# Q/K head transposition in the QKV phase moved from TensorE to VectorE block transposes with a DRAM round trip

A Trainium2 kernel in raw Bass, reviewed for correctness before it was run.

## The reference

~~~python
import math
import jax, jax.numpy as jnp
from jax import lax
import numpy as np
D_MODEL = 2048
BATCH = 1
SEQ = 256
DEPTH = 1
HEAD_DIM = 128
A_Q_HEADS = 8
A_KV_HEADS = 2
A_WINDOW = 128
A_BLOCK = 128
B_HEADS = 8
GRID_W = 64
B_WIN_R = 8
B_WIN_C = 16
B_QBLK_R = 8
B_QBLK_C = 16
D_FF = 5632
MACARON_W = 0.5
RMS_EPS = 1e-6
NEG_INF = -1e30
A_Q_W = A_Q_HEADS * HEAD_DIM
A_KV_W = A_KV_HEADS * HEAD_DIM
B_W = B_HEADS * HEAD_DIM
IN_PROJ_W = A_Q_W + 2 * A_KV_W + 3 * B_W + 2 * D_MODEL
kernel_name = "hybrid_window_gqa_natten2d_macaron"
def rms_norm(x, g):
    xf = x.astype(jnp.float32)
    y = xf * lax.rsqrt(jnp.mean(xf * xf, axis=-1, keepdims=True) + RMS_EPS)
    return (y * g.astype(jnp.float32)).astype(x.dtype)
def swiglu_ffn(x, w_in, w_out):
    g, u = jnp.split(x @ w_in, 2, axis=-1)
    return (jax.nn.silu(g) * u) @ w_out
def alibi_slopes(n_heads):
    return np.array([2.0 ** (-8.0 * (i + 1) / n_heads) for i in range(n_heads)], dtype=np.float32)
def windowed_gqa(q, k, v, sink):
    b, s, hq, d = q.shape
    hkv = k.shape[2]
    grp = hq // hkv
    nb = s // A_BLOCK
    nshift = 1 + 2 * (A_WINDOW // A_BLOCK)
    span = nshift * A_BLOCK
    pad = ((0, 0), (A_WINDOW, A_WINDOW), (0, 0), (0, 0))
    kp = jnp.pad(k, pad)
    vp = jnp.pad(v, pad)
    kb = jnp.concatenate([kp[:, j * A_BLOCK: j * A_BLOCK + s].reshape(b, nb, A_BLOCK, hkv, d)
                          for j in range(nshift)], axis=2)
    vb = jnp.concatenate([vp[:, j * A_BLOCK: j * A_BLOCK + s].reshape(b, nb, A_BLOCK, hkv, d)
                          for j in range(nshift)], axis=2)
    qb = q.reshape(b, nb, A_BLOCK, hkv, grp, d)
    scores = jnp.einsum('bnqkgd,bnskd->bnkgqs', qb, kb).astype(jnp.float32) * (d ** -0.5)
    a = np.arange(A_BLOCK)[:, None]
    jj = np.arange(span)[None, :]
    absd = np.abs(a + A_WINDOW - jj).astype(np.float32)
    key_pos = np.arange(nb)[:, None, None] * A_BLOCK - A_WINDOW + jj[None]
    valid = (absd[None] <= A_WINDOW) & (key_pos >= 0) & (key_pos < s)
    slopes = alibi_slopes(hq).reshape(hkv, grp, 1, 1)
    bias = jnp.asarray(-slopes * absd[None, None])
    logits = jnp.where(jnp.asarray(valid)[None, :, None, None], scores + bias[None, None], NEG_INF)
    sink_l = jnp.broadcast_to(sink.astype(jnp.float32).reshape(1, 1, hkv, grp, 1, 1),
                              logits.shape[:-1] + (1,))
    p = jax.nn.softmax(jnp.concatenate([logits, sink_l], axis=-1), axis=-1)[..., :-1]
    out = jnp.einsum('bnkgqs,bnskd->bnqkgd', p.astype(v.dtype), vb)
    return out.reshape(b, s, hq * d)
def neighbourhood_attention_2d(q, k, v, rpb):
    b, s, h, d = q.shape
    rows = s // GRID_W
    kr = min(B_WIN_R, rows)
    kc = min(B_WIN_C, GRID_W)
    qr = math.gcd(rows, B_QBLK_R)
    qc = math.gcd(GRID_W, B_QBLK_C)
    lr = min(qr + kr - 1, rows)
    lc = min(qc + kc - 1, GRID_W)
    nrb = rows // qr
    ncb = GRID_W // qc
    rs = np.clip(np.arange(rows) - kr // 2, 0, rows - kr)
    cs = np.clip(np.arange(GRID_W) - kc // 2, 0, GRID_W - kc)
    key_rows = np.minimum(rs[::qr], rows - lr)[:, None] + np.arange(lr)
    key_cols = np.minimum(cs[::qc], GRID_W - lc)[:, None] + np.arange(lc)
    q_rows = np.arange(nrb)[:, None] * qr + np.arange(qr)
    q_cols = np.arange(ncb)[:, None] * qc + np.arange(qc)
    dr = key_rows[:, None, :] - q_rows[:, :, None]
    dc = key_cols[:, None, :] - q_cols[:, :, None]
    rstart = rs[q_rows][:, :, None]
    cstart = cs[q_cols][:, :, None]
    vr = (key_rows[:, None, :] >= rstart) & (key_rows[:, None, :] < rstart + kr)
    vc = (key_cols[:, None, :] >= cstart) & (key_cols[:, None, :] < cstart + kc)
    full = (nrb, ncb, qr, qc, lr, lc)
    valid = (vr[:, None, :, None, :, None] & vc[None, :, None, :, None, :]).reshape(nrb, ncb, qr * qc, lr * lc)
    ridx = np.broadcast_to(np.clip(dr + B_WIN_R - 1, 0, 2 * B_WIN_R - 2)[:, None, :, None, :, None], full)
    cidx = np.broadcast_to(np.clip(dc + B_WIN_C - 1, 0, 2 * B_WIN_C - 2)[None, :, None, :, None, :], full)
    ridx = ridx.reshape(nrb, ncb, qr * qc, lr * lc)
    cidx = cidx.reshape(nrb, ncb, qr * qc, lr * lc)
    bias = rpb.astype(jnp.float32)[:, ridx, cidx].transpose(1, 2, 0, 3, 4)
    def gather_blocks(t):
        t5 = t.reshape(b, rows, GRID_W, h, d)
        tr = jnp.take(t5, key_rows.reshape(-1), axis=1).reshape(b, nrb, lr, GRID_W, h, d)
        tb = jnp.take(tr, key_cols.reshape(-1), axis=3).reshape(b, nrb, lr, ncb, lc, h, d)
        return tb.transpose(0, 1, 3, 2, 4, 5, 6).reshape(b, nrb, ncb, lr * lc, h, d)
    qg = q.reshape(b, nrb, qr, ncb, qc, h, d).transpose(0, 1, 3, 2, 4, 5, 6).reshape(b, nrb, ncb, qr * qc, h, d)
    kg = gather_blocks(k)
    vg = gather_blocks(v)
    scores = jnp.einsum('bijqhd,bijkhd->bijhqk', qg, kg).astype(jnp.float32) * (d ** -0.5)
    logits = jnp.where(jnp.asarray(valid)[None, :, :, None], scores + bias[None], NEG_INF)
    p = jax.nn.softmax(logits, axis=-1)
    out = jnp.einsum('bijhqk,bijkhd->bijqhd', p.astype(v.dtype), vg)
    out = out.reshape(b, nrb, ncb, qr, qc, h * d).transpose(0, 1, 3, 2, 4, 5)
    return out.reshape(b, s, h * d)
def hybrid_mixer(u, w_in, b_gate, sink_a, rpb_b, w_up_a, w_up_b, w_out):
    b, s, _ = u.shape
    cuts = np.cumsum([A_Q_W, A_KV_W, A_KV_W, B_W, B_W, B_W, D_MODEL]).tolist()
    qa, ka, va, qb, kb, vb, ga, gb = jnp.split(u @ w_in, cuts, axis=-1)
    bga, bgb = jnp.split(b_gate, 2)
    ya = windowed_gqa(qa.reshape(b, s, A_Q_HEADS, HEAD_DIM),
                      ka.reshape(b, s, A_KV_HEADS, HEAD_DIM),
                      va.reshape(b, s, A_KV_HEADS, HEAD_DIM), sink_a) @ w_up_a
    yb = neighbourhood_attention_2d(qb.reshape(b, s, B_HEADS, HEAD_DIM),
                                    kb.reshape(b, s, B_HEADS, HEAD_DIM),
                                    vb.reshape(b, s, B_HEADS, HEAD_DIM), rpb_b) @ w_up_b
    m = jax.nn.sigmoid(ga + bga) * ya + jax.nn.sigmoid(gb + bgb) * yb
    return m @ w_out
def setup_inputs(seed: int = 0) -> dict:
    key = jax.random.key(seed)
    ks = jax.random.split(key, 20)
    f32 = jnp.float32
    def w(k, shape, fan_in):
        return jax.random.normal(k, shape, f32) * (fan_in ** -0.5)
    def gain(k):
        return 1.0 + 0.05 * jax.random.normal(k, (DEPTH, D_MODEL), f32)
    return {
        "x": jax.random.normal(ks[0], (BATCH, SEQ, D_MODEL), f32),
        "ffn1_pre_g": gain(ks[1]),
        "ffn1_w_in": w(ks[2], (DEPTH, D_MODEL, 2 * D_FF), D_MODEL),
        "ffn1_w_out": w(ks[3], (DEPTH, D_FF, D_MODEL), D_FF),
        "ffn1_post_g": gain(ks[4]),
        "mix_pre_g": gain(ks[5]),
        "w_in": w(ks[6], (DEPTH, D_MODEL, IN_PROJ_W), D_MODEL),
        "b_gate": 0.01 * jax.random.normal(ks[7], (DEPTH, 2 * D_MODEL), f32),
        "sink_a": jax.random.normal(ks[8], (DEPTH, A_Q_HEADS), f32),
        "rpb_b": 0.02 * jax.random.normal(ks[9], (DEPTH, B_HEADS, 2 * B_WIN_R - 1, 2 * B_WIN_C - 1), f32),
        "w_up_a": w(ks[10], (DEPTH, A_Q_W, D_MODEL), A_Q_W),
        "w_up_b": w(ks[11], (DEPTH, B_W, D_MODEL), B_W),
        "w_out": w(ks[12], (DEPTH, D_MODEL, D_MODEL), D_MODEL),
        "mix_post_g": gain(ks[13]),
        "ffn2_pre_g": gain(ks[14]),
        "ffn2_w_in": w(ks[15], (DEPTH, D_MODEL, 2 * D_FF), D_MODEL),
        "ffn2_w_out": w(ks[16], (DEPTH, D_FF, D_MODEL), D_FF),
        "ffn2_post_g": gain(ks[17]),
    }
def reference(x, ffn1_pre_g, ffn1_w_in, ffn1_w_out, ffn1_post_g, mix_pre_g, w_in, b_gate, sink_a,
              rpb_b, w_up_a, w_up_b, w_out, mix_post_g, ffn2_pre_g, ffn2_w_in, ffn2_w_out, ffn2_post_g):
    h = x
    for l in range(DEPTH):
        f1 = swiglu_ffn(rms_norm(h, ffn1_pre_g[l]), ffn1_w_in[l], ffn1_w_out[l])
        h = h + MACARON_W * rms_norm(f1, ffn1_post_g[l])
        mix = hybrid_mixer(rms_norm(h, mix_pre_g[l]), w_in[l], b_gate[l], sink_a[l], rpb_b[l],
                           w_up_a[l], w_up_b[l], w_out[l])
        h = h + rms_norm(mix, mix_post_g[l])
        f2 = swiglu_ffn(rms_norm(h, ffn2_pre_g[l]), ffn2_w_in[l], ffn2_w_out[l])
        h = h + MACARON_W * rms_norm(f2, ffn2_post_g[l])
    return h
_drawn_inputs = setup_inputs
def setup_inputs(seed=0):
    import zlib
    import numpy as np
    out = dict(_drawn_inputs(seed))
    spreads = {}
    factors = {'b_gate': 8.0, 'rpb_b': 6.602, 'ffn2_post_g': 3.582}
    for name, (base, spread) in spreads.items():
        noise = np.random.default_rng([zlib.crc32(name.encode()), seed]).standard_normal(out[name].shape)
        drawn = base * np.exp(spread * noise) if base else spread * noise
        out[name] = __import__('jax').numpy.asarray(drawn.astype(out[name].dtype))
    for name, factor in factors.items():
        out[name] = (out[name] * factor).astype(out[name].dtype)
    return out
~~~

## The kernel before

This version passed the check below.

Parts that the change does not touch are left out, as marked.

~~~python
import concourse.bass as bass
from concourse import mybir
import numpy as np
F32 = mybir.dt.float32
F32R = mybir.dt.float32r
ALU = mybir.AluOpType
ACT = mybir.ActivationFunctionType
AX = mybir.AxisListType
P = 128
SEQ = 256
TT = SEQ // P
D = 2048
DC = D // P
DFF = 5632
FC = DFF // P
NB = 512
QK_BLOCKS = 9
GATE_BLOCKS = 2 * D // NB
A_Q, A_KV, B_H = 8, 2, 8
HD = 128
SCALE = HD ** -0.5
GRID_W, ROWS = 64, SEQ // 64
RPB_C = 31
RPB_USED = 2 * ROWS - 1
PADW = 2 * GRID_W - 1
EPS = 1e-6
RAW = 4
WS = 8
SKEW = 8
UNITS = 24
RPB_FIRST = 32
RPB_EVERY = 36
WARM = 16
FFN_IN_BLOCKS = 2 * DFF // NB
OUT_BLOCKS = D // NB
C_F1IN = 0
C_F1OUT = C_F1IN + FFN_IN_BLOCKS * DC
C_QKV = C_F1OUT + OUT_BLOCKS * FC
C_GATE = C_QKV + QK_BLOCKS * DC
C_UP = C_GATE + GATE_BLOCKS * DC
C_WOUT = C_UP + OUT_BLOCKS * 2 * A_Q
C_F2IN = C_WOUT + OUT_BLOCKS * DC
C_F2OUT = C_F2IN + FFN_IN_BLOCKS * DC
C_END = C_F2OUT + OUT_BLOCKS * FC
B_F1IN = 0
B_F1OUT = B_F1IN + FFN_IN_BLOCKS
B_QKV = B_F1OUT + OUT_BLOCKS
B_GATE = B_QKV + QK_BLOCKS
B_UP = B_GATE + GATE_BLOCKS
B_WOUT = B_UP + 2 * OUT_BLOCKS
B_F2IN = B_WOUT + OUT_BLOCKS
B_F2OUT = B_F2IN + FFN_IN_BLOCKS
B_END = B_F2OUT + OUT_BLOCKS
M_F1 = 0
M_MIX = FFN_IN_BLOCKS // 2
M_F2 = M_MIX + OUT_BLOCKS
Z_F1 = 0
Z_MIX = FFN_IN_BLOCKS // 2
Z_F2 = Z_MIX + OUT_BLOCKS - 1
QK_HEADS = [(0, 4), (4, 4), (8, 2), (10, 4), (14, 4), (18, 4), (22, 4)]
SLOPES = [2.0 ** (-8.0 * (i + 1) / A_Q) for i in range(A_Q)]
def freed_before(b):
    return b // 2 * TT
def chunks_through(b):
    for first_b, first_c, chunks in ((B_F2OUT, C_F2OUT, FC), (B_F2IN, C_F2IN, DC), (B_WOUT, C_WOUT, DC), (B_UP, C_UP, 8),
                                     (B_QKV, C_QKV, DC), (B_F1OUT, C_F1OUT, FC), (B_F1IN, C_F1IN, DC)):
        if b >= first_b:
            return first_c + (b - first_b + 1) * chunks
def in_second_ring(c):
    return any(n - WS <= c < n or n + WS <= c < n + 2 * WS for n in (C_QKV, C_F2IN))
def slots_of(c):
    return 2 * WS if any(n - WS <= c < n + 2 * WS for n in (C_QKV, C_F2IN)) else WS
def roots_through(norm, t=0):
    return norm + norm // 2 + 1 + (t if norm % 2 else 0)
def unit_tile(u):
    if u < 2 * SKEW:
        return u % SKEW, range(u // SKEW, u // SKEW + 1)
    return u - SKEW, range(TT)
def layer_kernel(nc, x, ffn1_pre_g, ffn1_w_in, ffn1_w_out, ffn1_post_g, mix_pre_g, w_in, b_gate,
# ... lines 80 to 83 left out
    with ctx:
# ... lines 85 to 93 left out
        XH, _ = place("XH", [P, DC, SEQ], F32R)
        XL, o_xl = place("XL", [P, DC, SEQ], F32R)
        MH, o_m = place("MH", [P, FC, SEQ], F32R)
        ML, _ = place("ML", [P, FC, SEQ], F32R)
        raw, _ = place("raw", [P, RAW, 2, NB], F32)
        WH, _ = place("WH", [P, WS, NB], F32R)
        WL, _ = place("WL", [P, WS, NB], F32R)
# ... lines 101 to 117 left out
        QT, _ = place("QT", [P, 26, SEQ], F32, o); o += 26 * SEQ * 4
        V, _ = place("V", [P, TT, 10 * HD], F32, o); o += TT * 10 * HD * 4
# ... lines 120 to 122 left out
        YH, _ = place("YH", [P, 8, 2, SEQ], F32R, o); o += 8 * 2 * SEQ * 4
# ... lines 124 to 128 left out
        EH, _ = place("EH", [P, WS, NB], F32R, o_m)
        EL, _ = place("EL", [P, WS, NB], F32R, o_m + FC * SEQ * 4)
# ... lines 131 to 136 left out
        Z, _ = place("Z", [P, TT, NB], F32, o_yl + 4096)
        Y, _ = place("Y", [P, TT, NB], F32, o_yl + 8192)
        Zmix, _ = place("Zmix", [P, TT, NB], F32, o_m)
        Ymix, _ = place("Ymix", [P, TT, NB], F32, o_m + 4096)
        zscr = nc.dram_tensor("turned_blocks", [TT * P * NB], F32)
        rscr = nc.dram_tensor("rpb_padded", [B_H * RPB_USED * GRID_W * PADW], F32)
        acc = ctx.enter_context(nc.psum_tensor("acc", [P, 4, NB], F32))
        tp = ctx.enter_context(nc.psum_tensor("tp", [P, 4, NB], F32))
        def weight_hi(c):
            return (EH if in_second_ring(c) else WH)[:, c % WS, :]
        def weight_lo(c):
            return (EL if in_second_ring(c) else WL)[:, c % WS, :]
        def turned(u):
            return tp[:, u % 4, 0:len(unit_tile(u)[1]) * P]
        def unit_of(x, u):
            c, tiles = unit_tile(u)
            return x[:, c, tiles[0] * P:(tiles[-1] + 1) * P]
        def sem(name):
            return ctx.enter_context(nc.semaphore(name))
        xT_landed = [sem(f"xT_landed{i}") for i in range(OUT_BLOCKS)]
        x_landed = [sem(f"x_landed{i}") for i in range(OUT_BLOCKS)]
        raw_landed = [sem(f"raw_landed{i}") for i in range(RAW)]
        gain_landed, sink_landed, post_gain_landed, gate_bias_landed, masks_landed = map(
            sem, ["gain_landed", "sink_landed", "post_gain_landed", "gate_bias_landed", "masks_landed"])
        rpb_landed = [sem(f"rpb_landed{i}") for i in range(B_H)]
        ident_ready, consts_ready, gain_ready, bias_ready = map(
            sem, ["ident_ready", "consts_ready", "gain_ready", "bias_ready"])
        pad_zeroed, pad_landed, pad_stored = map(sem, ["pad_zeroed", "pad_landed", "pad_stored"])
        hi_ready, lo_ready, chunk_done = sem("hi_ready"), sem("lo_ready"), sem("chunk_done")
        half_done = sem("half_done")
        acc_freed = [sem("acc_freed0"), sem("acc_freed1")]
        h_ready, xt_turned, xt_hi, xt_lo = map(sem, ["h_ready", "xt_turned", "xt_hi", "xt_lo"])
        squares_ready, ms_ready, rstd_ready = map(sem, ["squares_ready", "ms_ready", "rstd_ready"])
        m_ready, mt_turned, mt_hi, mt_lo = map(sem, ["m_ready", "mt_turned", "mt_hi", "mt_lo"])
        blocks_turned, blocks_stored, blocks_landed = map(sem, ["blocks_turned", "blocks_stored", "blocks_landed"])
        qt_turned, qt_act, qt_dve = map(sem, ["qt_turned", "qt_act", "qt_dve"])
        scores_done, logits_ready, nmax_ready, exp_ready, prob_ready = map(
            sem, ["scores_done", "logits_ready", "nmax_ready", "exp_ready", "prob_ready"])
        prob_turned, probT_ready, y_done, y_hi, y_lo = map(
            sem, ["prob_turned", "probT_ready", "y_done", "y_hi", "y_lo"])
        sig_ready = sem("sig_ready")
        dve_step = sem("dve_step")
        stored = sem("stored")
        W1I, W1O, WIN, WOUT = ffn1_w_in[0], ffn1_w_out[0], w_in[0], w_out[0]
        W2I, W2O, UPA, UPB = ffn2_w_in[0], ffn2_w_out[0], w_up_a[0], w_up_b[0]
        x_tiles = x.rearrange("b (t p) d -> p (b t) d", p=P)
        out_tiles = out.rearrange("b (t p) d -> p (b t) d", p=P)
        block = ctx.enter_context(nc.Block())
        @block.sync
        def _(sp):
# ... lines 187 to 189 left out
            def fetch_blocks(y, units, di):
                sp.wait_ge(blocks_stored, 16 * units + 16 * di)
                for j in range(4):
                    src = bass.AP(zscr, j * P, [[NB, 32], [32 * NB, TT * 4], [1, P]])
                    sp.dma_start(y[32 * j:32 * j + 32, :, :].rearrange("p t (i f) -> p (t i) f", i=4), src).then_inc(blocks_landed, 16)
            def load(chunk, weights, chunks, col, more=0, units=None, di=0, at=0, z=Z, y=Y):
                for k in range(0, chunks, 2):
                    if units is not None and k == at:
# ... lines 198 to 205 left out
            def ffn(c_in, c_out, wi, wo, z0, begun=0):
                if not begun:
                    load(c_in, wi, DC, 0)
                    begun = DC
                last = DFF // NB - 1
                load(c_in + begun, wi[(begun - DC) * P:, :], 2 * DC - begun, DFF)
                load(c_in + 2 * DC, wi, DC, NB)
                with sp.Fori(1, last) as i:
                    load(c_in + DC, wi, DC, i * NB + DFF, i * (2 * DC), z0, i)
                    load(c_in + 2 * DC, wi, DC, i * NB + NB, i * (2 * DC))
                load(c_out - DC, wi, DC, 2 * DFF - NB, 0, z0 + last)
                for b in range(OUT_BLOCKS):
                    if b == 0:
                        load(c_out, wo, FC, 0, 0, z0 + last + 1, 0, 16)
                    else:
                        load(c_out + b * FC, wo, FC, b * NB)
            sp.dma_start(gainsT[:, :], pre_gains).then_inc(gain_landed, 16)
            for j in range(OUT_BLOCKS):
                sp.dma_start(xT[:, 4 * j:4 * j + 4, :], x_turned[:, 4 * j:4 * j + 4, :]).then_inc(xT_landed[j], 16)
                load(C_F1IN + 2 * j, W1I[2 * j * P:, :], 2, 0)
            load(C_F1IN + 8, W1I[8 * P:, :], 4, 0)
            for j in range(2):
                sp.dma_start(h[:, :, j * NB:(j + 1) * NB], x_tiles[:, :, j * NB:(j + 1) * NB]).then_inc(x_landed[j], 16)
                load(C_F1IN + 12 + 2 * j, W1I[(12 + 2 * j) * P:, :], 2, 0)
            for j in range(2, 4):
                sp.dma_start(h[:, :, j * NB:(j + 1) * NB], x_tiles[:, :, j * NB:(j + 1) * NB]).then_inc(x_landed[j], 16)
                load(C_F1IN + DC + 2 * j - 4, W1I[(2 * j - 4) * P:, :], 2, DFF)
            ffn(C_F1IN, C_F1OUT, W1I, W1O, Z_F1, DC + 4)
            for b in range(QK_BLOCKS + GATE_BLOCKS):
                load(C_QKV + b * DC, WIN, DC, b * NB)
            for u in range(OUT_BLOCKS):
                if u < 2:
                    load(C_UP + u * 16, UPA, 8, u * NB)
                else:
                    load(C_UP + u * 16, UPA, 8, u * NB, 0, Z_MIX + u - 1, 0, 0, Zmix, Ymix)
                load(C_UP + u * 16 + 8, UPB, 8, u * NB)
            load(C_WOUT, WOUT, DC, 0, 0, Z_F2, 0, 0, Zmix, Ymix)
            for b in range(1, OUT_BLOCKS):
                load(C_WOUT + b * DC, WOUT, DC, b * NB)
            ffn(C_F2IN, C_F2OUT, W2I, W2O, Z_F2)
            for t in range(TT):
                for j in range(OUT_BLOCKS):
# ... lines 248 to 251 left out
        def _(pool):
            pool.memset(ident[:, :], 0.0).then_inc(ident_ready, 1)
            pool.wait_ge(ident_ready, 1)
            pool.affine_select(out=ident[:, :], in_=ident[:, :], compare_op=ALU.not_equal, fill=1.0, base=0,
                               pattern=[[-1, P]], channel_multiplier=1).then_inc(ident_ready, 1)
            pool.dma_start(sink[:, :], sink_a.broadcast_to([P, A_Q])).then_inc(sink_landed, 16)
# ... lines 258 to 280 left out
            for t in range(TT):
                inverse_root_of(1, t)
            pool.wait_ge(chunk_done, C_QKV)
            pool.dma_start(distA[:, :, :], alibi_dist.rearrange("(t p) k -> p t k", p=P)).then_inc(masks_landed, 16)
            pool.dma_start(maskB[:, :, :], natten_mask.rearrange("(t p) k -> p t k", p=P)).then_inc(masks_landed, 16)
            inverse_root(2)
            for hd in range(B_H):
                for r in range(ROWS):
                    pool.wait_ge(chunk_done, C_QKV + hd * DC + 12 + 4 * r)
                    half = slice((r % 2) * GRID_W, (r % 2 + 1) * GRID_W)
                    first = (hd * RPB_USED + ROWS - 1 - r) * GRID_W * PADW + GRID_W - 1
# ... lines 292 to 311 left out
        def _(act):
            def split_hi(c, more=0):
                if c % 2 == 0:
                    act.wait_ge(raw_landed[c // 2 % RAW], 16 * (c // 2 // RAW + 1) + more * (16 // (2 * RAW)))
                if c >= WS:
                    act.wait_ge(chunk_done, c - slots_of(c) + 1 + more)
                act.activation(weight_hi(c), raw[:, c // 2 % RAW, c % 2, :], ACT.Copy).then_inc(hi_ready, 1)
            def first_hi(c):
                act.wait_ge(xT_landed[c // 4], 16)
                act.activation(XH[:, c, :], xT[:, c, :], ACT.Copy, scale=gainT[:, c:c + 1]).then_inc(xt_hi, 1)
            def normed_hi(n, u):
                c = unit_tile(u)[0]
# ... lines 324 to 338 left out
            def silu_gate(b, norm, z_before=None, di=0):
# ... lines 340 to 343 left out
                for t in range(TT):
                    act.activation(tmp[:, t, :], acc[:, 2 * (b % 2) + t, :], ACT.Silu,
                                   scale=rstd[:, norm, t:t + 1]).then_inc(acc_freed[b % 2], 1)
            def turned_hi(dst, first):
                act.wait_ge(mt_turned, 2)
                for t in range(TT):
                    act.activation(dst[:, first:first + 4, t * P:(t + 1) * P],
                                   tp[:, t, :].rearrange("p (a b) -> p a b", a=4), ACT.Copy).then_inc(mt_hi, 1)
            def fetched_hi(y, z, dst, first, di=0):
                act.wait_ge(blocks_landed, 64 * (z + 1) + 64 * di)
                for t in range(TT):
                    act.activation(dst[:, bass.ds(first, 4), t * P:(t + 1) * P].rearrange("p a (i s) -> p a i s", i=4),
                                   y[:, t, :].rearrange("p (i a s) -> p a i s", i=4, a=4), ACT.Copy).then_inc(mt_hi, 1)
            def out_squares(b, norm, j):
                act.wait_ge(chunk_done, chunks_through(b))
# ... lines 359 to 396 left out
            def ffn(c_in, c_out, b_in, b_out, z0, norm, n):
# ... lines 398 to 403 left out
                for c in range(DC):
                    split_hi(c_in + DC + c)
                    if n == 0 and c < 6:
                        h_square(0, c // TT + 1, c % TT)
                    if c == (14 if n == 0 else 8):
                        silu_gate(b_in, norm)
                for c in range(DC):
# ... lines 411 to 423 left out
                    if c == 5:
                        fetched_hi(Y, z0 + last - 1, MH, 4 * last - 4)
                    if c == 8:
                        silu_gate(b_out - 2, norm, z0 + last)
                for b in range(OUT_BLOCKS):
                    for c in range(FC):
                        split_hi(c_out + b * FC + c)
                        if b == 0 and c == 22:
                            fetched_hi(Y, z0 + last, MH, 4 * last)
                        if b and c == 8:
                            out_squares(b_out + b - 1, norm + 1, b - 1)
            def copy_qt(q, first, k):
                act.wait_ge(qt_turned, q + 1)
                act.activation(QT[:, first:first + k, 0:P], tp[:, 2, 0:k * P].rearrange("p (a b) -> p a b", a=k),
                               ACT.Copy).then_inc(qt_act, 1)
            def exps(n, hd, a_head):
                act.wait_ge(nmax_ready, n + 1)
                if a_head:
                    act.activation(esink[:, n, :], nmax[:, n, :], ACT.Exp, bias=sink[:, hd:hd + 1]).then_inc(exp_ready, 1)
                for t in range(TT):
                    act.activation(prob[n % 2][:, t, :], prob[n % 2][:, t, :], ACT.Exp, bias=nmax[:, n, t:t + 1],
                                   accum_out=psum_[:, n, t:t + 1]).then_inc(exp_ready, 1)
            def copy_probT(n):
                act.wait_ge(prob_turned, n + 1)
                if n:
                    act.wait_ge(y_done, n)
                act.activation(probT[:, :, :], tp[:, 1, :].rearrange("p (a b) -> p a b", a=TT),
                               ACT.Copy).then_inc(probT_ready, 1)
            def split_y_hi(n, hd, a):
                act.wait_ge(y_done, n + 1)
                act.activation(YH[:, hd, a, :], tp[:, 2, 0:SEQ], ACT.Copy).then_inc(y_hi, 1)
            def finish_heads(c, g):
                if c == 2:
# ... lines 457 to 460 left out
            def sigmoids(u):
                for side in range(2):
                    b = B_GATE + side * OUT_BLOCKS + u
                    act.wait_ge(acc_freed[b % 2], freed_before(b) + TT)
                    for t in range(TT):
                        g = gates[:, t, side * D + u * NB:side * D + (u + 1) * NB]
                        act.activation(g, g, ACT.Sigmoid).then_inc(sig_ready, 1)
            act.wait_ge(ident_ready, 2)
            act.activation(neghalf[:, :], ident[:, 0:TT], ACT.Copy, scale=0.0, bias=-0.5).then_inc(consts_ready, 1)
            act.wait_ge(mt_lo, 1)
            ffn(C_F1IN, C_F1OUT, B_F1IN, B_F1OUT, Z_F1, 0, 0)
            enter(1, C_QKV, B_QKV - 1)
            for b in range(1, QK_BLOCKS):
                for c in range(DC):
                    split_hi(C_QKV + b * DC + c)
                    if c == 12 and b - 1 < len(QK_HEADS):
                        copy_qt(b - 1, *QK_HEADS[b - 1])
            act.wait_ge(sink_landed, 16)
            for g in range(GATE_BLOCKS):
                for c in range(DC):
                    split_hi(C_GATE + g * DC + c)
                    if g:
                        finish_heads(c, g - 1)
                    if c == 9:
                        exps(2 * g, g, False)
                    if c == 11:
                        exps(2 * g + 1, g, True)
                    if c == 15:
                        copy_probT(2 * g)
            for u in range(OUT_BLOCKS):
                for c in range(16):
# ... lines 492 to 496 left out
                    if u >= 2 and c == 5:
                        fetched_hi(Ymix, Z_MIX + u - 2, XH, 4 * (u - 2))
            for b in range(OUT_BLOCKS):
                for c in range(DC):
# ... lines 501 to 512 left out
        def _(dve):
# ... lines 514 to 539 left out
            def gate_times_up(b, norm, di=0):
                dve.wait_ge(chunk_done, chunks_through(b) + 2 * DC * di)
                dve.wait_ge(acc_freed[(b - 1) % 2], freed_before(b - 1) + TT + 2 * di)
                dve.wait_ge(rstd_ready, roots_through(norm))
                for t in range(TT):
                    dve.scalar_tensor_tensor(out=tmp[:, t, :], in0=acc[:, 2 * (b % 2) + t, :],
                                             scalar=rstd[:, norm, t:t + 1], in1=tmp[:, t, :],
                                             op0=ALU.mult, op1=ALU.mult).then_inc(acc_freed[b % 2], 1)
                dve.wait_ge(acc_freed[b % 2], freed_before(b) + TT + 2 * di)
                turn_blocks(Z)
            def turn_blocks(z):
                for t in range(TT):
                    dve.transpose(z[:, t, :].rearrange("p (j a s) -> p a j s", j=4, a=4),
                                  tmp[:, t, :].rearrange("p (a j s) -> p a j s", a=4, j=4)).then_inc(blocks_turned, 1)
            def fetched_lo(y, j, hi, lo, first, di=0):
                for t in range(TT):
                    dve.wait_ge(mt_hi, TT * j + t + 1 + TT * di)
                    dve.tensor_tensor(lo[:, bass.ds(first, 4), t * P:(t + 1) * P].rearrange("p a (i s) -> p a i s", i=4),
                                      y[:, t, :].rearrange("p (i a s) -> p a i s", i=4, a=4),
                                      hi[:, bass.ds(first, 4), t * P:(t + 1) * P].bitcast(F32).rearrange("p a (i s) -> p a i s", i=4),
                                      ALU.subtract).then_inc(mt_lo, 1)
            def turned_lo(j, hi, lo, first):
                for t in range(TT):
                    dve.wait_ge(mt_hi, TT * j + t + 1)
# ... lines 564 to 567 left out
            def times_post_gain(b, n, j, gp, weight, t):
                dve.wait_ge(post_gain_landed, 16 * (n + 1))
                dve.wait_ge(squares_ready, TT * OUT_BLOCKS * (2 * n + 1) + TT * j + t + 1)
                dve.scalar_tensor_tensor(out=fg[:, t, j * NB:(j + 1) * NB], in0=acc[:, 2 * (b % 2) + t, :],
                                         scalar=weight, in1=gp[:, j * NB:(j + 1) * NB],
                                         op0=ALU.mult, op1=ALU.mult).then_inc(acc_freed[b % 2], 1)
            def block_times_post_gain(b, n, j, gp, weight):
                dve.wait_ge(chunk_done, chunks_through(b))
# ... lines 576 to 583 left out
            def scaled(b_last, n, t):
                dve.wait_ge(acc_freed[(b_last - 1) % 2], freed_before(b_last - 1) + TT)
                dve.wait_ge(acc_freed[b_last % 2], freed_before(b_last) + t + 1)
                dve.wait_ge(rstd_ready, roots_through(2 * n + 1, t))
            def update_h(n, t, j):
# ... lines 589 to 629 left out
            def ffn(c_in, c_out, b_in, b_out, m0, norm, n):
                if n == 0:
# ... lines 632 to 634 left out
                    for c in range(DC):
                        split_lo(c_in + DC + c)
                        if c == 8:
                            dve.wait_ge(squares_ready, TT * OUT_BLOCKS)
                            mean_square(0)
                else:
                    for c in range(DC):
                        split_lo(c_in + DC + c)
# ... lines 643 to 662 left out
                        split_lo(c_out + b * FC + c)
                        if b == 0 and c == 8:
                            gate_times_up(b_out - 1, norm)
                        if b == 0 and c == 22:
                            fetched_lo(Y, m0 + last, MH, ML, 4 * last)
                        if b and c == 8:
                            block_times_post_gain(b_out + b - 1, n, b - 1, gp_ffn, 0.5)
            def read_qkv(q):
                b = B_QKV + q
                dve.wait_ge(chunk_done, chunks_through(b))
                if q == 0:
                    dve.wait_ge(rstd_ready, roots_through(2))
                else:
                    dve.wait_ge(qt_turned, min(q, len(QK_HEADS)))
                for t in range(TT):
                    a, r = acc[:, 2 * (b % 2) + t, :], rstd[:, 2, t:t + 1]
                    if q in (0, 1, 3, 4):
                        dve.tensor_scalar(tmp[:, t, :], a, r, SCALE, ALU.mult, ALU.mult).then_inc(acc_freed[b % 2], 1)
                    elif q in (5, 6):
                        dve.tensor_scalar(tmp[:, t, :], a, r, None, ALU.mult).then_inc(acc_freed[b % 2], 1)
                    elif q == 2:
                        half = A_KV * HD
                        dve.tensor_scalar(tmp[:, t, 0:half], a[:, 0:half], r, None, ALU.mult)
                        dve.tensor_scalar(V[:, t, 0:half], a[:, half:2 * half], r, None, ALU.mult).then_inc(acc_freed[b % 2], 1)
                    else:
                        v0 = A_KV * HD + (q - 7) * NB
                        dve.tensor_scalar(V[:, t, v0:v0 + NB], a, r, None, ALU.mult).then_inc(acc_freed[b % 2], 1)
            def mask_bias(hd):
                dve.wait_ge(masks_landed, 32)
                dve.wait_ge(rpb_landed[hd], 16 * ROWS)
                dve.tensor_tensor(biasB[:, hd, :, :], biasB[:, hd, :, :], maskB[:, :, :], ALU.add).then_inc(bias_ready, 1)
            def copy_qt(q, first, k):
                dve.wait_ge(qt_turned, q + 1)
                dve.tensor_copy(QT[:, first:first + k, P:2 * P],
                                tp[:, 3, 0:k * P].rearrange("p (a b) -> p a b", a=k)).then_inc(qt_dve, 1)
            def read_gate(g):
                b = B_GATE + g
                dve.wait_ge(chunk_done, chunks_through(b))
                dve.wait_ge(gate_bias_landed, 16 * TT * (g + 1))
                for t in range(TT):
                    o = gates[:, t, g * NB:(g + 1) * NB]
                    dve.scalar_tensor_tensor(out=o, in0=acc[:, 2 * (b % 2) + t, :], scalar=rstd[:, 2, t:t + 1], in1=o,
                                             op0=ALU.mult, op1=ALU.add).then_inc(acc_freed[b % 2], 1)
            def logits(n, hd, a_head):
                dve.wait_ge(scores_done, n + 1)
                if n >= 2:
                    dve.wait_ge(prob_turned, n - 1)
                else:
                    dve.wait_ge(qt_turned, len(QK_HEADS))
                    dve.wait_ge(bias_ready, B_H)
                s = tp[:, 3 if a_head else 0, :].rearrange("p (t k) -> p t k", t=TT)
                if a_head:
                    dve.scalar_tensor_tensor(out=prob[n % 2][:, :, :], in0=distA[:, :, :], scalar=-SLOPES[hd], in1=s,
                                             op0=ALU.mult, op1=ALU.add).then_inc(logits_ready, 1)
                else:
                    dve.tensor_tensor(prob[n % 2][:, :, :], s, biasB[:, hd, :, :], ALU.add).then_inc(logits_ready, 1)
                dve.wait_ge(logits_ready, n + 1)
                done(dve.reduce_max(smax[:, n, :], prob[n % 2][:, :, :], AX.X))
                if a_head:
                    dve.tensor_scalar(nmax[:, n, :], smax[:, n, :], sink[:, hd:hd + 1], -1.0, ALU.max, ALU.mult).then_inc(nmax_ready, 1)
                else:
                    dve.tensor_scalar(nmax[:, n, :], smax[:, n, :], -1.0, None, ALU.mult).then_inc(nmax_ready, 1)
            def probabilities(n, hd, a_head):
                dve.wait_ge(exp_ready, 5 * hd + (5 if a_head else 2))
                if a_head:
                    done(dve.tensor_tensor(psum_[:, n, :], psum_[:, n, :], esink[:, n, :], ALU.add))
# ... lines 729 to 731 left out
            def split_y_lo(n, hd, a):
                dve.wait_ge(y_hi, n + 1)
                dve.tensor_tensor(YL[:, hd, a, :], tp[:, 2, 0:SEQ], YH[:, hd, a, :].bitcast(F32),
                                  ALU.subtract).then_inc(y_lo, 1)
            def mix_a(u):
# ... lines 737 to 739 left out
                for t in range(TT):
                    dve.tensor_tensor(tmp[:, t, :], acc[:, 2 * (b % 2) + t, :], gates[:, t, u * NB:(u + 1) * NB],
                                      ALU.mult).then_inc(acc_freed[b % 2], 1)
            def mix_b(u):
                b = B_UP + 2 * u + 1
                dve.wait_ge(chunk_done, chunks_through(b))
                for t in range(TT):
                    g = gates[:, t, D + u * NB:D + (u + 1) * NB]
                    dve.tensor_tensor(g, acc[:, 2 * (b % 2) + t, :], g, ALU.mult).then_inc(acc_freed[b % 2], 1)
                for x in (b - 1, b):
                    dve.wait_ge(acc_freed[x % 2], freed_before(x) + TT)
                for t in range(TT):
                    g = gates[:, t, D + u * NB:D + (u + 1) * NB]
                    dve.tensor_tensor(tmp[:, t, :], tmp[:, t, :], g, ALU.add).then_inc(m_ready, 1)
                if u < OUT_BLOCKS - 1:
                    dve.wait_ge(m_ready, TT * (u + 1))
                    turn_blocks(Zmix)
            dve.wait_ge(gain_landed, 16)
            dve.tensor_copy(gainT[:, :], gainsT[:, :]).then_inc(mt_lo, 1)
            dve.wait_ge(mt_lo, 1)
            ffn(C_F1IN, C_F1OUT, B_F1IN, B_F1OUT, M_F1, 0, 0)
            enter(1, C_QKV, B_QKV - 1, gp_ffn, 0.5)
            for b in range(1, QK_BLOCKS):
                for c in range(DC):
                    split_lo(C_QKV + b * DC + c)
                    if c == 8:
                        read_qkv(b - 1)
                    if c == 12 and b - 1 < len(QK_HEADS):
                        copy_qt(b - 1, *QK_HEADS[b - 1])
                    if b >= 2 and c == 14:
                        mask_bias(b - 2)
            dve.wait_ge(sink_landed, 16)
            dve.wait_ge(masks_landed, 32)
            for g in range(GATE_BLOCKS):
                for c in range(DC):
                    split_lo(C_GATE + g * DC + c)
                    if c == 4 and g == 0:
                        mask_bias(B_H - 1)
                    if c == 2 and g:
                        split_y_lo(2 * g - 2, g - 1, 1)
                    if c == 5 and g:
# ... lines 781 to 830 left out
        def _(pe):
            def half(c, b, t, hi, lo, first, last):
                a, tok = acc[:, 2 * (b % 2) + t, :], slice(t * P, (t + 1) * P)
                pe.matmul(a, hi[:, tok], weight_hi(c), start=first, stop=False)
                pe.matmul(a, hi[:, tok], weight_lo(c), start=False, stop=False)
                return pe.matmul(a, lo[:, tok], weight_hi(c), start=False, stop=last)
            def chunk(c, b, hi, lo, first, last, more=0):
                pe.wait_ge(lo_ready, c + 1 + more)
                for t in range(TT):
# ... lines 840 to 854 left out
            def acc_free(b, di=0):
                if freed_before(b):
                    pe.wait_ge(acc_freed[b % 2], freed_before(b) + 2 * di)
            def turn_h(n, u):
                c, tiles = unit_tile(u)
# ... lines 860 to 862 left out
                for k, t in enumerate(tiles):
                    tr = pe.transpose(tp[:, u % 4, k * P:(k + 1) * P], h[:, t, c * P:(c + 1) * P], ident[:, :])
                tr.then_inc(xt_turned, 1)
            def first_block(c0, b):
                acc_free(b)
# ... lines 868 to 892 left out
            def turn_m():
                for t in range(TT):
                    for a in range(4):
                        tr = pe.transpose(tp[:, t, a * P:(a + 1) * P], tmp[:, t, a * P:(a + 1) * P], ident[:, :])
                tr.then_inc(mt_turned, 1)
            def ffn(c_in, c_out, b_in, b_out, m0, n):
                acc_free(b_in + 1)
# ... lines 900 to 910 left out
                for c in range(DC):
                    chunk(c_out - DC + c, b, XH[:, c, :], XL[:, c, :], c == 0, c == DC - 1)
                for j in range(OUT_BLOCKS - 1):
                    b = b_out + j
                    acc_free(b)
                    for c in range(FC):
                        if j == 0 and c == 0:
                            pe.wait_ge(mt_lo, 1 + TT * (m0 + last))
                        if j == 0 and c == 4 * last:
                            pe.wait_ge(mt_lo, 1 + TT * (m0 + last + 1))
                        chunk(c_out + j * FC + c, b, MH[:, c, :], ML[:, c, :], c == 0, c == FC - 1)
                skewed_block(c_out + (OUT_BLOCKS - 1) * FC, b_out + OUT_BLOCKS - 1, FC, MH, ML, n)
            def turn_qk(q, k):
                b = B_QKV + q
                pe.wait_ge(acc_freed[b % 2], freed_before(b) + TT)
                if q:
                    pe.wait_ge(qt_act, q)
                    pe.wait_ge(qt_dve, q)
                for t in range(TT):
                    for a in range(k):
                        tr = pe.transpose(tp[:, 2 + t, a * P:(a + 1) * P], tmp[:, t, a * P:(a + 1) * P], ident[:, :])
                tr.then_inc(qt_turned, 1)
            def scores(n, qi, ki, bank):
                if n == 0:
                    pe.wait_ge(qt_act, len(QK_HEADS))
                    pe.wait_ge(qt_dve, len(QK_HEADS))
                if n >= 2:
                    pe.wait_ge(logits_ready, n - 1)
                for t in range(TT):
                    mm = pe.matmul(tp[:, bank, t * SEQ:(t + 1) * SEQ], QT[:, qi, t * P:(t + 1) * P], QT[:, ki, :],
                                   start=True, stop=True)
                mm.then_inc(scores_done, 1)
            def turn_prob(n):
                pe.wait_ge(prob_ready, TT * (n + 1))
                if n:
                    pe.wait_ge(probT_ready, n)
                for kt in range(TT):
                    for t in range(TT):
                        o = kt * SEQ + t * P
                        tr = pe.transpose(tp[:, 1, o:o + P], prob[n % 2][:, t, kt * P:(kt + 1) * P], ident[:, :])
                tr.then_inc(prob_turned, 1)
            def weighted_values(n, v0):
                if n == 0:
                    for b in (B_GATE - 2, B_GATE - 1):
                        pe.wait_ge(acc_freed[b % 2], freed_before(b) + TT)
                pe.wait_ge(probT_ready, n + 1)
                if n:
                    pe.wait_ge(y_lo, n)
                for kt in range(TT):
                    mm = pe.matmul(tp[:, 2, 0:SEQ], V[:, kt, v0:v0 + HD], probT[:, kt, :], start=kt == 0, stop=kt == TT - 1)
                mm.then_inc(y_done, 1)
            pe.wait_ge(ident_ready, 2)
            for k in range(WARM):
                tr = pe.transpose(tp[:, 3, 0:P], ident[:, :], ident[:, :])
            tr.then_inc(mt_turned, 1)
            first_block(C_F1IN, B_F1IN)
            ffn(C_F1IN, C_F1OUT, B_F1IN, B_F1OUT, M_F1, 1)
            enter(1, C_QKV, B_QKV)
            for j in range(1, QK_BLOCKS):
                acc_free(B_QKV + j)
                for c in range(DC):
                    if c == 3 and j - 1 < len(QK_HEADS):
                        turn_qk(j - 1, QK_HEADS[j - 1][1])
                    chunk(C_QKV + j * DC + c, B_QKV + j, XH[:, c, :], XL[:, c, :], c == 0, c == DC - 1)
            for g in range(GATE_BLOCKS):
                acc_free(B_GATE + g)
                for c in range(DC):
                    if c == 0:
                        scores(2 * g, 10 + g, 18 + g, 0)
                        scores(2 * g + 1, g, 8 + g // 4, 3)
                    if c == 7:
                        turn_prob(2 * g)
                    if c == 9:
                        turn_prob(2 * g + 1)
                    if c == 10:
# ... lines 986 to 1014 left out
INPUTS = ["x", "ffn1_pre_g", "ffn1_w_in", "ffn1_w_out", "ffn1_post_g", "mix_pre_g", "w_in", "b_gate", "sink_a",
# ... lines 1016 to 1024 left out
def kernel(**inputs):
# ... lines 1026 to 1035 left out
    args = [nc.dram_tensor(n, a.shape, mybir.dt.from_np(a.dtype), kind="ExternalInput").ap() for n, a in arrays.items()]
    out = nc.dram_tensor("out_h", (1, SEQ, D), F32, kind="ExternalOutput").ap()
# ... lines 1038 to 1041 left out
~~~

## The change

The change takes the Q and K head transposes off TensorE. VectorE turns each projected block in 32x32 pieces into `Z`. The SP queue stores `Z` to `zscr` and fetches it regrouped into `Y`, and ScalarE and VectorE copy one token tile each from `Y` into `QT`. This is the route the FFN and mixer blocks already use, so seven new units are numbered from `Z_QK` and the later units move up by seven. TensorE loses its transposes and its waits on the copies inside the QKV loop.

~~~diff
--- before.py
+++ after.py
@@ -54,9 +54,10 @@
 M_F1 = 0
 M_MIX = FFN_IN_BLOCKS // 2
 M_F2 = M_MIX + OUT_BLOCKS
 Z_F1 = 0
-Z_MIX = FFN_IN_BLOCKS // 2
+Z_QK = FFN_IN_BLOCKS // 2
+Z_MIX = Z_QK + 7
 Z_F2 = Z_MIX + OUT_BLOCKS - 1
 QK_HEADS = [(0, 4), (4, 4), (8, 2), (10, 4), (14, 4), (18, 4), (22, 4)]
 SLOPES = [2.0 ** (-8.0 * (i + 1) / A_Q) for i in range(A_Q)]
 def freed_before(b):
@@ -168,9 +169,9 @@
         h_ready, xt_turned, xt_hi, xt_lo = map(sem, ["h_ready", "xt_turned", "xt_hi", "xt_lo"])
         squares_ready, ms_ready, rstd_ready = map(sem, ["squares_ready", "ms_ready", "rstd_ready"])
         m_ready, mt_turned, mt_hi, mt_lo = map(sem, ["m_ready", "mt_turned", "mt_hi", "mt_lo"])
         blocks_turned, blocks_stored, blocks_landed = map(sem, ["blocks_turned", "blocks_stored", "blocks_landed"])
-        qt_turned, qt_act, qt_dve = map(sem, ["qt_turned", "qt_act", "qt_dve"])
+        qt_act, qt_dve = map(sem, ["qt_act", "qt_dve"])
         scores_done, logits_ready, nmax_ready, exp_ready, prob_ready = map(
             sem, ["scores_done", "logits_ready", "nmax_ready", "exp_ready", "prob_ready"])
         prob_turned, probT_ready, y_done, y_hi, y_lo = map(
             sem, ["prob_turned", "probT_ready", "y_done", "y_hi", "y_lo"])
@@ -231,9 +232,12 @@
                 sp.dma_start(h[:, :, j * NB:(j + 1) * NB], x_tiles[:, :, j * NB:(j + 1) * NB]).then_inc(x_landed[j], 16)
                 load(C_F1IN + DC + 2 * j - 4, W1I[(2 * j - 4) * P:, :], 2, DFF)
             ffn(C_F1IN, C_F1OUT, W1I, W1O, Z_F1, DC + 4)
             for b in range(QK_BLOCKS + GATE_BLOCKS):
-                load(C_QKV + b * DC, WIN, DC, b * NB)
+                if 2 <= b < 2 + len(QK_HEADS):
+                    load(C_QKV + b * DC, WIN, DC, b * NB, 0, Z_QK + b - 2)
+                else:
+                    load(C_QKV + b * DC, WIN, DC, b * NB)
             for u in range(OUT_BLOCKS):
                 if u < 2:
                     load(C_UP + u * 16, UPA, 8, u * NB)
                 else:
@@ -432,11 +436,11 @@
                             fetched_hi(Y, z0 + last, MH, 4 * last)
                         if b and c == 8:
                             out_squares(b_out + b - 1, norm + 1, b - 1)
             def copy_qt(q, first, k):
-                act.wait_ge(qt_turned, q + 1)
-                act.activation(QT[:, first:first + k, 0:P], tp[:, 2, 0:k * P].rearrange("p (a b) -> p a b", a=k),
-                               ACT.Copy).then_inc(qt_act, 1)
+                act.wait_ge(blocks_landed, 64 * (Z_QK + q + 1))
+                act.activation(QT[:, first:first + k, 0:P].rearrange("p a (i s) -> p a i s", i=4),
+                               Y[:, 0, :].rearrange("p (i a s) -> p a i s", i=4, a=4)[:, 0:k, :, :], ACT.Copy).then_inc(qt_act, 1)
             def exps(n, hd, a_head):
                 act.wait_ge(nmax_ready, n + 1)
                 if a_head:
                     act.activation(esink[:, n, :], nmax[:, n, :], ACT.Exp, bias=sink[:, hd:hd + 1]).then_inc(exp_ready, 1)
@@ -472,10 +476,10 @@
             enter(1, C_QKV, B_QKV - 1)
             for b in range(1, QK_BLOCKS):
                 for c in range(DC):
                     split_hi(C_QKV + b * DC + c)
-                    if c == 12 and b - 1 < len(QK_HEADS):
-                        copy_qt(b - 1, *QK_HEADS[b - 1])
+                    if c == 5 and b >= 2:
+                        copy_qt(b - 2, *QK_HEADS[b - 2])
             act.wait_ge(sink_landed, 16)
             for g in range(GATE_BLOCKS):
                 for c in range(DC):
                     split_hi(C_GATE + g * DC + c)
@@ -671,10 +675,8 @@
                 b = B_QKV + q
                 dve.wait_ge(chunk_done, chunks_through(b))
                 if q == 0:
                     dve.wait_ge(rstd_ready, roots_through(2))
-                else:
-                    dve.wait_ge(qt_turned, min(q, len(QK_HEADS)))
                 for t in range(TT):
                     a, r = acc[:, 2 * (b % 2) + t, :], rstd[:, 2, t:t + 1]
                     if q in (0, 1, 3, 4):
                         dve.tensor_scalar(tmp[:, t, :], a, r, SCALE, ALU.mult, ALU.mult).then_inc(acc_freed[b % 2], 1)
@@ -686,16 +688,19 @@
                         dve.tensor_scalar(V[:, t, 0:half], a[:, half:2 * half], r, None, ALU.mult).then_inc(acc_freed[b % 2], 1)
                     else:
                         v0 = A_KV * HD + (q - 7) * NB
                         dve.tensor_scalar(V[:, t, v0:v0 + NB], a, r, None, ALU.mult).then_inc(acc_freed[b % 2], 1)
+                if q < len(QK_HEADS):
+                    dve.wait_ge(acc_freed[b % 2], freed_before(b) + TT)
+                    turn_blocks(Z)
             def mask_bias(hd):
                 dve.wait_ge(masks_landed, 32)
                 dve.wait_ge(rpb_landed[hd], 16 * ROWS)
                 dve.tensor_tensor(biasB[:, hd, :, :], biasB[:, hd, :, :], maskB[:, :, :], ALU.add).then_inc(bias_ready, 1)
             def copy_qt(q, first, k):
-                dve.wait_ge(qt_turned, q + 1)
-                dve.tensor_copy(QT[:, first:first + k, P:2 * P],
-                                tp[:, 3, 0:k * P].rearrange("p (a b) -> p a b", a=k)).then_inc(qt_dve, 1)
+                dve.wait_ge(blocks_landed, 64 * (Z_QK + q + 1))
+                dve.tensor_copy(QT[:, first:first + k, P:2 * P].rearrange("p a (i s) -> p a i s", i=4),
+                                Y[:, 1, :].rearrange("p (i a s) -> p a i s", i=4, a=4)[:, 0:k, :, :]).then_inc(qt_dve, 1)
             def read_gate(g):
                 b = B_GATE + g
                 dve.wait_ge(chunk_done, chunks_through(b))
                 dve.wait_ge(gate_bias_landed, 16 * TT * (g + 1))
@@ -707,9 +712,8 @@
                 dve.wait_ge(scores_done, n + 1)
                 if n >= 2:
                     dve.wait_ge(prob_turned, n - 1)
                 else:
-                    dve.wait_ge(qt_turned, len(QK_HEADS))
                     dve.wait_ge(bias_ready, B_H)
                 s = tp[:, 3 if a_head else 0, :].rearrange("p (t k) -> p t k", t=TT)
                 if a_head:
                     dve.scalar_tensor_tensor(out=prob[n % 2][:, :, :], in0=distA[:, :, :], scalar=-SLOPES[hd], in1=s,
@@ -761,12 +765,12 @@
             enter(1, C_QKV, B_QKV - 1, gp_ffn, 0.5)
             for b in range(1, QK_BLOCKS):
                 for c in range(DC):
                     split_lo(C_QKV + b * DC + c)
+                    if c == 5 and b >= 2:
+                        copy_qt(b - 2, *QK_HEADS[b - 2])
                     if c == 8:
                         read_qkv(b - 1)
-                    if c == 12 and b - 1 < len(QK_HEADS):
-                        copy_qt(b - 1, *QK_HEADS[b - 1])
                     if b >= 2 and c == 14:
                         mask_bias(b - 2)
             dve.wait_ge(sink_landed, 16)
             dve.wait_ge(masks_landed, 32)
@@ -919,18 +923,8 @@
                         if j == 0 and c == 4 * last:
                             pe.wait_ge(mt_lo, 1 + TT * (m0 + last + 1))
                         chunk(c_out + j * FC + c, b, MH[:, c, :], ML[:, c, :], c == 0, c == FC - 1)
                 skewed_block(c_out + (OUT_BLOCKS - 1) * FC, b_out + OUT_BLOCKS - 1, FC, MH, ML, n)
-            def turn_qk(q, k):
-                b = B_QKV + q
-                pe.wait_ge(acc_freed[b % 2], freed_before(b) + TT)
-                if q:
-                    pe.wait_ge(qt_act, q)
-                    pe.wait_ge(qt_dve, q)
-                for t in range(TT):
-                    for a in range(k):
-                        tr = pe.transpose(tp[:, 2 + t, a * P:(a + 1) * P], tmp[:, t, a * P:(a + 1) * P], ident[:, :])
-                tr.then_inc(qt_turned, 1)
             def scores(n, qi, ki, bank):
                 if n == 0:
                     pe.wait_ge(qt_act, len(QK_HEADS))
                     pe.wait_ge(qt_dve, len(QK_HEADS))
@@ -968,10 +962,8 @@
             enter(1, C_QKV, B_QKV)
             for j in range(1, QK_BLOCKS):
                 acc_free(B_QKV + j)
                 for c in range(DC):
-                    if c == 3 and j - 1 < len(QK_HEADS):
-                        turn_qk(j - 1, QK_HEADS[j - 1][1])
                     chunk(C_QKV + j * DC + c, B_QKV + j, XH[:, c, :], XL[:, c, :], c == 0, c == DC - 1)
             for g in range(GATE_BLOCKS):
                 acc_free(B_GATE + g)
                 for c in range(DC):
~~~

## The check

The check is the build for the chip, then a run in the instruction-level simulator with its race detector on. The run must end, and the outputs must be finite and agree with the reference within bounds. The ways it can end:

A. it passes
B. a data race: two accesses to the same memory (SBUF, PSUM or DRAM) that nothing orders, a PSUM bank conflict among them
C. a semaphore race: a wait that different increments can meet, or an increment or clear that is not ordered with a wait and can change what the wait sees
D. deadlock or hang: instructions wait on each other for ever, whether the build finds the cycle, the simulator stops, or the run times out
E. NaN or inf turns up in an output or on the way
F. wrong values: finite, but they differ from the reference by more than the check allows
G. a read of memory that was never written or still holds another tile's data, or an access out of bounds
H. the build refuses the kernel: no space, an operand or instruction that the hardware rules do not allow, or a check of the builder such as low-precision accumulation
I. the chip stops the program with an error

## The review, before the run

**Unit numbering on the SP side (least trusted).** Part of `load` is not shown, but its convention follows from its callers.
- `fetch_blocks` waits `blocks_stored, 16 * units + 16 * di`.
- The first call carrying units is the FFN loop at `i = 1`, with `z0 = 0`, so it waits for 16. That is exactly the first store.
- `units` is therefore a count that includes the current unit. The `blocks_turned` wait must follow the same count.
- FFN1 makes 11 such calls: 1 to 9 in the loop, then `z0 + last` = 10, then `z0 + last + 1` = 11.
- The mixer agrees. Its first call, at `u = 2`, passes `Z_MIX + u - 1`, which is `Z_MIX + 1`. `fetched_hi(Ymix, Z_MIX + u - 2, ...)` uses the zero-based index and adds one itself.

The new call is `load(C_QKV + b * DC, WIN, DC, b * NB, 0, Z_QK + b - 2)`. At `b = 2` it passes 11, but the first QK unit is the 12th. All seven calls pass 11 to 17 where 12 to 18 is needed. The consumers are numbered correctly: `copy_qt` waits `64 * (Z_QK + q + 1)`, which is 768 for q = 0.

**What the low count does at b = 2.**
- `blocks_turned` already stands at 22 from FFN1, so the store of `Z` does not wait for the transposes of q = 0.
- The raw ring holds 8 chunks. SP reaches this load once about chunk c = 7 of block 1 has been split.
- VectorE runs `read_qkv(0)` and `turn_blocks(Z)` only after splitting c = 8. Nothing orders the DMA read of `Z` against the VectorE writes.
- `fetch_blocks` waits `blocks_stored` >= 176, which FFN1 already reached. The four fetches can read `zscr` while the store is still writing it.
- Sharing the SP queue does not help. The Trainium skill page "DMA: Bandwidth & Descriptors" says that a DMA reading what an earlier one wrote must wait on the earlier DMA's completion semaphore.

This gives two unordered pairs at the first QK unit: `Z` in SBUF and `zscr` in DRAM. Later units repeat them. The next `turn_blocks(Z)` is exposed as well. Without a detector the result would be stale heads and wrong values.

**Deadlock.** Each unit still adds 16 to `blocks_stored` and 64 to `blocks_landed`, so `copy_qt` is released. The totals are 18 units before the mixer, and `Z_MIX` = 18 matches them. The waits are too weak rather than unreachable.

**Semaphore race.** With the low count, the fetch for q = 1 waits for 192 while store q = 1 may be in flight. The data race comes first.

**`Z`/`Y` memory.** They sit inside `YL`, which `split_y_lo` writes only from the gate phase on, after the last `copy_qt(6)` at `b = 8`. The placement lines that could put another QKV-phase buffer there, such as `biasB`, are not shown. That is a further overlap risk.

**`tmp`.** `acc_freed[b % 2], freed_before(b) + TT` orders the tensor_scalar writes before `turn_blocks`. Where the next `read_qkv` overwrites `tmp`, it first waits on `chunk_done`, which TensorE raises only after waiting for `lo_ready` increments that VectorE issued after `turn_blocks`. For q = 2 the second half of `tmp` is old but written, and `[:, 0:k]` drops those heads.

**`Y` reuse.** Both copies of q happen at c = 5 of block q + 2. The next fetch is issued after SP has seen later chunks split, which follows both copies.

**Layout.** `Y` is viewed as `"p (i a s) -> p a i s"` and `QT` as `"p a (i s) -> p a i s"`, the same mapping as `fetched_hi`. Slicing `a` to k is legal, and the dtypes are all F32.

**PSUM.** Banks 2 and 3 lose the QK transposes. `scores` still waits for `qt_act` and `qt_dve` to reach 7, and both are incremented seven times. No shown use of `qt_turned` remains.

**`logits`.** `scores_done` already follows all the QT copies, so dropping the `qt_turned` wait is safe.

Chances: A 4%, B 83%, C 4%, D 2%, E 1%, F 4%, G 1%, H 1%, I 0%.

Forecast: B.

## The result

The version failed with a data race.

~~~text
RaceCondition: Single-core race (core 0)
WRITE(Z_89) without proper synchronization with prior op READ(Z_89) that updates blocks_stored to 192, but this WRITE only waited on blocks_stored >= 176. The prior op is SDMA packets on HWDGE queue of SP (qSPDynamicHW) engines 0,1,2,3,4,5,6,7,8,9,10,11,12,13,14,15 (#344 on engine 0).
Prior Instruction I-538 :  SP DMACopy wait:S[blocks_turned]>=22 out=[dt.float32@turned_blocks_set:[[512, 128], [65536, 2], [1, 512]]] in=[dt.float32@Z_89_set:[[1024, 128], [512, 2], [1, 512]]] queue=qSPDynamicHW mode=Copy oob_is_err=True cce_op=AluOpType.bypass single_packet=False ant_dge_precooked=True  update:S[blocks_stored]+=16
Current Instruction I-5500 : DVE StreamTranspose wait:S[acc_freed0]>=28 out=[dt.float32@Z_89_set:[[1024, 128], [32, 4], [128, 4], [1, 32]]] in=[dt.float32@tmp_57_set:[[1024, 128], [1, 512]]]  update:S[blocks_turned]++1
~~~

## The repair

A later version passed the same check. Against the failing version:

~~~diff
--- before.py
+++ after.py
@@ -228,19 +228,19 @@
             for j in range(2):
                 sp.dma_start(h[:, :, j * NB:(j + 1) * NB], x_tiles[:, :, j * NB:(j + 1) * NB]).then_inc(x_landed[j], 16)
                 load(C_F1IN + 12 + 2 * j, W1I[(12 + 2 * j) * P:, :], 2, 0)
             for j in range(2, 4):
                 sp.dma_start(h[:, :, j * NB:(j + 1) * NB], x_tiles[:, :, j * NB:(j + 1) * NB]).then_inc(x_landed[j], 16)
                 load(C_F1IN + DC + 2 * j - 4, W1I[(2 * j - 4) * P:, :], 2, DFF)
             ffn(C_F1IN, C_F1OUT, W1I, W1O, Z_F1, DC + 4)
             for b in range(QK_BLOCKS + GATE_BLOCKS):
                 if 2 <= b < 2 + len(QK_HEADS):
-                    load(C_QKV + b * DC, WIN, DC, b * NB, 0, Z_QK + b - 2)
+                    load(C_QKV + b * DC, WIN, DC, b * NB, 0, Z_QK + b - 1)
                 else:
                     load(C_QKV + b * DC, WIN, DC, b * NB)
             for u in range(OUT_BLOCKS):
                 if u < 2:
                     load(C_UP + u * 16, UPA, 8, u * NB)
                 else:
                     load(C_UP + u * 16, UPA, 8, u * NB, 0, Z_MIX + u - 1, 0, 0, Zmix, Ymix)
                 load(C_UP + u * 16 + 8, UPB, 8, u * NB)
             load(C_WOUT, WOUT, DC, 0, 0, Z_F2, 0, 0, Zmix, Ymix)
~~~

## Why

**The fault.** The faulty line is the new SP call in the QKV loop: `load(C_QKV + b * DC, WIN, DC, b * NB, 0, Z_QK + b - 2)`. Its sixth argument, `units`, is a count of turned units that includes the one to be stored. The call passes a zero-based index, so it is one too low.

**Evidence for the convention.** The first call with units in the FFN loop is at `i` = 1 with `z0` = 0. Its fetch waits `16 * units + 16 * di` = 16, one completed store. The mixer's first call, at `u` = 2, passes `Z_MIX + u - 1` = `Z_MIX + 1`. The consumers, by contrast, take a zero-based index and add one themselves: `64 * (z + 1)` in `fetched_hi` and `64 * (Z_QK + q + 1)` in `copy_qt`.

**The numbers in the message.**
- FFN1 turns `FFN_IN_BLOCKS // 2` = 11 units. With two transposes each, `blocks_turned` stands at 22. With one store each, `blocks_stored` stands at 176.
- The prior instruction updates `blocks_stored` to 192 = 12 × 16, so it is the twelfth store, the one for q = 0. It carries `wait:S[blocks_turned]>=22`, which is 2 × 11. Its own transposes bring the count to 24, so it needs 24.
- The current instruction waits `S[acc_freed0]>=28`. In `read_qkv` the wait is `freed_before(b) + TT`. With b = `B_QKV` = 22 + 4 = 26 this is 26 + 2 = 28 on `acc_freed[0]`, so q = 0. The transpose is the q = 0 write of `Z` that this same store was meant to read.

**The order of events.** SP reaches the `b` = 2 load while block 1 is still being split. Its wait for 22 was met during FFN1, by the transposes of its last unit, so the store of `Z` goes out. VectorE then reaches `read_qkv(0)` at c == 8 and writes `Z`. All that VectorE knows about stores comes from the last FFN1 unit, whose fetch waited for 176. This is an inference from the waits shown, and it agrees with "only waited on blocks_stored >= 176". The read should follow the write, but it came first and unordered, so the detector reports the write against it.

**The repair.** One line changes: `Z_QK + b - 2` becomes `Z_QK + b - 1`. The calls now pass 12 to 18.
- For q = 0 the store waits for 24 transposes and the fetch for `blocks_stored` >= 192.
- `copy_qt(0)` waits `blocks_landed` >= 768, which proves that the store finished reading `Z`. VectorE runs it at c == 5, before `read_qkv(1)` at c == 8 rewrites `Z`.
- The last QK call passes 18, and the mixer goes on with 19.

This is a cure and not a way to quiet the check, because the store now waits for the data it moves. The shifted `Z_MIX`, the `copy_qt` thresholds, the layout views and the removal of `qt_turned` are all unchanged in the passing version. They have no part in the fault.

**Not settled.** The fetch of q = 0 waited for only 176, so it could also read `zscr` before the twelfth store had landed. The run stopped at the `Z` pair, and no report shows the DRAM pair. The wrong values that would follow without the detector were not run.

## On a chip

It would do harm on a chip: the store may copy old data, or a half-written `Z`, into `zscr`, and `QT` would then hold wrong heads with no error raised. The `Z` part rests on the code, since the wait for 22 is met before any QK transpose; the early fetch from `zscr` rests on the Trainium skill page "DMA: Bandwidth & Descriptors", by which only the completion semaphore orders one DMA after another. No run on a chip is shown.

## The review in hindsight

The review was right. The deciding step was to read the meaning of `units` from the older callers: the FFN loop's first fetch waits for 16, and the mixer passes `Z_MIX + u - 1`. Against that, "At `b = 2` it passes 11, but the first QK unit is the 12th". It also placed SP's release near c = 7 of block 1, before VectorE's `read_qkv(0)` at c = 8. It predicted that `blocks_turned` = 22 would let the store through, and the message shows that number.

It named two pairs, `Z` and `zscr`. Only `Z` was reported, so the other stays a reading of the code. The overlap risk it left open around `Z`/`Y` placement did not show in the repaired run, and its argument for `Y` reuse met no objection there: that run kept those lines and passed.

## What to carry to other kernels

When a new phase joins a pipeline that counts units on shared semaphores, check for each argument whether it is a zero-based index or a count that includes the current unit. Work out the first new trip in numbers against the totals left by the phase before. A wait that those old totals already meet gives no order against the work of the new trip, and it does not hang, so matching grand totals do not prove it right.
